# A change to a kernel

A Trainium2 kernel in raw Bass. Each change is traced through the code before it is run; then its result is given, and at the end why.

## The inputs

From the reference program:

~~~python
D_MODEL = 1024
BATCH = 1
SEQ = 1024
DEPTH = 2
DEC_BATCH = 8
DEC_SEQ = 8
PAST_LEN = 8192
PAGE_SIZE = 128
N_EVEN = (DEPTH + 1) // 2
N_ODD = DEPTH // 2
HG_HEADS = 4
HG_KDIM = 128
HG_VDIM = D_MODEL // 2 // HG_HEADS
HG_QDIM = HG_HEADS * HG_KDIM
HG_WIDTH = HG_HEADS * HG_VDIM
MLA_HEADS = 4
QK_NOPE = 128
QK_ROPE = 64
V_HEAD = 128
Q_LORA = 384
KV_LORA = 256
LAT_DIM = KV_LORA + QK_ROPE
MLA_WIDTH = MLA_HEADS * V_HEAD
MLA_SCALE = (QK_NOPE + QK_ROPE) ** -0.5
ROPE_THETA = 10000.0
Q_BLOCK = 128
NEG_BIG = -1e30
TINY = 1e-30
GLA_HEADS = 4
GLA_KEY = D_MODEL // 2
GLA_VAL = D_MODEL
GLA_HK = GLA_KEY // GLA_HEADS
GLA_HV = GLA_VAL // GLA_HEADS
GATE_RANK = 16
GATE_TAU = 16.0
D_FF = 4 * D_MODEL
CHUNK = 64
EPS = 1e-6
EVEN_SPLIT = [HG_QDIM, HG_QDIM, HG_WIDTH, HG_WIDTH, Q_LORA, KV_LORA, QK_ROPE]
EVEN_COLS = sum(EVEN_SPLIT)
ODD_SPLIT = [GLA_KEY, GLA_KEY, GLA_VAL, GLA_VAL, GATE_RANK]
ODD_COLS = sum(ODD_SPLIT)
kernel_name = 'hybrid_hgrn2_mla_gla_decode_step'
~~~

The reference program's inputs, by name, type and shape:

~~~text
x_prompt: float32 [1, 1024, 1024]
x_sample: float32 [8, 8, 1024]
cache_mla: float32 [1, 640, 128, 320]
state_hgrn: float32 [1, 8, 4, 128, 128]
state_gla: float32 [1, 8, 4, 128, 256]
page_table: int32 [8, 64]
norm_mix: float32 [2, 1024]
norm_mlp: float32 [2, 1024]
norm_final: float32 [1024]
w_in_even: float32 [1, 1024, 2752]
lower_bounds: float32 [1, 512]
hgrn_norm: float32 [1, 128]
q_norm: float32 [1, 384]
w_uq: float32 [1, 384, 768]
kv_norm: float32 [1, 256]
w_uk: float32 [1, 4, 256, 128]
w_uv: float32 [1, 4, 256, 128]
w_out_even: float32 [1, 1024, 1024]
w_in_odd: float32 [1, 1024, 3088]
w_alpha2: float32 [1, 16, 512]
b_alpha: float32 [1, 512]
gla_norm: float32 [1, 256]
w_out_odd: float32 [1, 1024, 1024]
w_up: float32 [2, 1024, 4096]
w_down: float32 [2, 4096, 1024]
~~~

## The kernel

This version passes the check below. Parts that the changes do not touch are left out, as marked.

~~~python
from contextlib import ExitStack
import numpy as np
import concourse.bass as bass
from concourse import mybir
F32 = mybir.dt.float32
F32R = mybir.dt.float32r
I32 = mybir.dt.int32
ACT = mybir.ActivationFunctionType
ALU = mybir.AluOpType
AX = mybir.AxisListType
P = 128
D = 1024
KD = D // P
SEQ = 1024
NB, TS = 8, 8
NS = NB * TS
T = SEQ + NS
HEADS = 4
CHUNKS = [(0, 384), (384, 352), (736, 352)]
NC = len(CHUNKS)
# ... lines 21 to 51 left out
    def sem(self, name):
        self.sems.append(self.nc.alloc_semaphore(f"{self.name}_{name}"))
        return self.sems[-1]
    def block(self):
        return self.stack.enter_context(self.nc.Block())
def r32(ap):
    return ap.bitcast(F32)
def mm3(pe, out, w_hi, w_lo, x_hi, x_lo, first, last):
# ... lines 60 to 65 stand in the diff
def load_stage(nc, K, following):
    with Stage(nc, "load") as s:
        xin = s.sb("xin", [P, 2, D])
        tp = [s.ps(f"tp{i}", [P, 4, P]) for i in range(4)]
        const_in, ident_in, xin_in = s.sem("const_in"), s.sem("ident_in"), [s.sem("xin_in0"), s.sem("xin_in1")]
        xin_used, turned, following_in = s.sem("xin_used"), s.sem("turned"), s.sem("following_in")
        copied_lo, copied_hi = s.sem("copied_lo"), s.sem("copied_hi")
        block = s.block()
        xp, xs = K.x_prompt, K.x_sample
        @block.sync
        def _(sp):
            sp.dma_start(K.ident[:], K.c_ident).then_inc(ident_in, 16)
# ... lines 78 to 88 left out
        def _(pool):
            pool.memset(K.ones[:], 1.0)
            pool.memset(K.eps[:], EPS)
            with nc.allow_non_contiguous_dma(reason="a column of each norm weight, once"):
# ... lines 93 to 96 left out
        def _(pe):
            def turn(tile, i, rows):
                for half in range(2):
                    pe.wait_ge(copied_lo if half == 0 else copied_hi, tile + 1)
                    for k in range(4):
                        c = (4 * half + k) * P
                        last = pe.transpose(tp[2 * i + half][:, k, 0:rows], xin[0:rows, i, c:c + P],
                                            K.ident[0:rows, 0:rows])
                    last.then_inc(turned, 1)
            pe.wait_ge(ident_in, 16)
            with pe.Fori(0, 4) as j:
                for i in range(2):
                    pe.wait_ge(xin_in[i], j * 16 + 16)
# ... lines 110 to 115 stand in the diff
            with eng.Fori(0, 4) as j:
                for i in range(2):
                    eng.wait_ge(turned, j * 4 + (2 * i + half + 1))
                    copy(dst[:, :, bass.ds(j * 2 * P + i * P, P)], tp[2 * i + half][:]).then_inc(copied, 1)
                    if half:
                        eng.sem_inc(xin_used, 1)
            eng.wait_ge(turned, 17 + half)
            copy(dst[:, :, SEQ:T], tp[half][:, :, 0:NS]).then_inc(copied, 1)
# ... lines 124 to 127 left out
        def _(dve):
            copy_out(dve, lambda o, x: dve.tensor_copy(o, x), 1, copied_hi)
def store_stage(nc, K):
    with Stage(nc, "store") as s:
        y, sq = s.sb("y", [P, 4, D]), s.sb("sq", [P, D])
        mean, root, rstd = s.sb("mean", [P, 9]), s.sb("root", [P, 9]), s.sb("rstd", [P, 9])
        weight = s.sb("weight", [P, D])
        tp = [s.ps(f"tp{i}", [P, D]) for i in range(4)]
# ... lines 136 to 144 left out
        def _(pe):
            for tile in range(TILES):
                if tile >= 4:
                    pe.wait_ge(normed, tile - 3)
                for k in range(KD):
                    last = pe.transpose(tp[tile % 4][0:rows(tile), k * P:(k + 1) * P],
                                        K.xT[:, k, tile * P:tile * P + rows(tile)], K.ident[:])
                last.then_inc(turned, 1)
        @block.scalar
        def _(act):
            for tile in range(TILES):
# ... lines 156 to 159 left out
                act.activation(sq[0:n], tp[tile % 4][0:n], ACT.Square, accum_out=mean[0:n, tile:tile + 1]).then_inc(squared, 1)
                act.wait_ge(squared, tile + 1)
                act.activation(root[0:n, tile:tile + 1], mean[0:n, tile:tile + 1], ACT.Sqrt, scale=1.0 / D,
                               bias=K.eps[0:n, 0:1]).then_inc(rooted, 1)
        @block.vector
        def _(dve):
            dve.wait_ge(weight_in, 16)
            for tile in range(TILES):
# ... lines 168 to 173 left out
                dve.scalar_tensor_tensor(out=y[0:n, tile % 4, :], in0=tp[tile % 4][0:n], scalar=rstd[0:n, tile:tile + 1],
# ... lines 175 to 184 left out
class Norm:
    SUMS = [(0, 512), (512, 512), (1024, NS)]
    def __init__(self, s, K, sq=None):
        self.K = K
        self.sq = s.sb("sq", [P, 2, T]) if sq is None else sq
        self.acc, self.rstd = s.sb("acc", [P, T]), s.sb("rstd", [P, T])
        self.psum = [s.ps("sum0", [P, 512]), s.ps("sum1", [P, 512])]
        self.squared, self.sq_used = s.sem("squared"), s.sem("sq_used")
        self.mean_in, self.logged, self.rstd_ready = s.sem("mean_in"), s.sem("logged"), s.sem("rstd_ready")
# ... lines 194 to 205 left out
    def pe(self, pe):
        pe.wait_ge(self.sq_used, KD - 1)
        for c, (t0, tn) in enumerate(self.SUMS):
            if c == 2:
                pe.wait_ge(self.logged, 1)
            out = self.psum[c % 2][:, 0:tn]
            pe.matmul(out, self.K.ones[:], self.acc[:, t0:t0 + tn], start=True, stop=True).then_inc(self.mean_in, 1)
    def act_rstd(self, act):
        for c, (t0, tn) in enumerate(self.SUMS):
            act.wait_ge(self.mean_in, c + 1)
            act.activation(self.rstd[:, t0:t0 + tn], self.psum[c % 2][:, 0:tn], ACT.Ln,
                           scale=1.0 / D, bias=self.K.eps[:, 0:1]).then_inc(self.logged, 1)
        act.wait_ge(self.logged, len(self.SUMS))
        act.activation(self.rstd[:], self.rstd[:], ACT.Exp, scale=-0.5).then_inc(self.rstd_ready, 1)
def split_x(K, norm, x_hi, x_lo):
    def high(act, k, done):
        act.activation(x_hi[:, k, :], K.xT[:, k, :], ACT.Copy, scale=K.norms[:, norm, k:k + 1]).then_inc(done, 1)
    def low(dve, k, done):
        dve.scalar_tensor_tensor(out=x_lo[:, k, :], in0=K.xT[:, k, :], scalar=K.norms[:, norm, k:k + 1],
# ... lines 225 to 243 left out
def first_two_groups(pe, bank, w, x_hi, x_lo, first, xlo_done, summed, norm):
    LAG = 2
    for step in range(KD + LAG):
# ... lines 247 to 260 left out
        if norm is not None and step == KD - 1:
            norm.pe(pe)
def mlp_stage(nc, K, name, norm, w_up, w_down, following):
    UP, DOWN = 4, KD
    blocks = FF // (UP * P)
    with Stage(nc, name) as s:
# ... lines 267 to 270 left out
        bank = [[s.ps(f"bank{i}{c}", [P, 512]) for c in range(NC)] for i in range(2)]
        n = Norm(s, K)
        rstd = n.rstd
        high, low_x = split_x(K, norm, x_hi, x_lo)
# ... lines 275 to 396 left out
        def _(pe):
# ... lines 398 to 411 left out
            def down(j, d):
# ... lines 413 to 428 left out
                        t0, tn = CHUNKS[c]
                        last = mm3(pe, bank[i][c][:, 0:tn], w[0][:, f, :], w[1][:, f, :],
                                   a_hi[:, f, t0:t0 + tn], a_lo[:, f, t0:t0 + tn], f == 0, f == UP - 1)
                    if d:
                        last.then_inc(down_summed, 1)
                if d == 0:
                    for c, (t0, tn) in enumerate(CHUNKS):
                        f = UP - 1
# ... lines 437 to 442 stand in the diff
                up(0, u)
            for d in range(DOWN):
                down(0, d)
            with pe.Fori(1, blocks) as j:
                for u in range(UP):
# ... lines 448 to 453 stand in the diff
    N = len(GROUPS)
    BASE = dict(q=Z_Q, f=Z_F, i=Z_I, g=Z_G, cq=Z_CQ, ckv=Z_CKV, kr=Z_KR)
    at = {name: g for g, name in enumerate(GROUPS)}
    LATENT = range(at["cq", 0], at["kr", 0] + 1)
    STORED = [g for g in range(N) if g not in LATENT]
    SUM_Q, SUM_KV = at["ckv", 0], at["f", 0]
    FORM_Q, FORM_KV = at["ckv", 1], at["f", 1]
    def column(g):
        return BASE[GROUPS[g][0]] + GROUPS[g][1] * P
    with Stage(nc, "even") as s:
# ... lines 464 to 466 left out
        bank = [[s.ps(f"bank{i}{c}", [P, 512]) for c in range(NC)] for i in range(2)]
        zout, norm = s.sb("zout", [P, 2, T]), Norm(s, K)
        norm_q, norm_kv = s.sb("norm_q", [P, 3]), s.sb("norm_kv", [P, 2])
        rstd = norm.rstd
# ... lines 471 to 478 left out
        lat_squared, lat_added, lat_mean, lat_logged, lat_rstd, lat_normed = (s.sem(n) for n in (
            "lat_squared", "lat_added", "lat_mean", "lat_logged", "lat_rstd", "lat_normed"))
# ... lines 481 to 483 left out
        LATENTS = dict(q=(0, 3, Q_LORA, norm_q), kv=(3, 2, KV_LORA, norm_kv))
# ... lines 485 to 525 left out
        def _(act):
# ... lines 527 to 535 left out
            def squares(n, name):
                slot, count, _, _ = LATENTS[name]
                for k in range(count):
# ... lines 539 to 543 left out
                    out = norm.sq[:, k % 2, :] if k else sums[n]
                    act.activation(out, K.xT[:, slot + k, :], ACT.Square).then_inc(lat_squared, 1)
            def root(n, name):
                _, _, size, _ = LATENTS[name]
                for c, (t0, tn) in enumerate(Norm.SUMS):
                    act.wait_ge(lat_mean, 3 * n + c + 1)
                    act.activation(sums[n][:, t0:t0 + tn], norm.psum[c % 2][:, 0:tn], ACT.Ln, scale=1.0 / size,
                                   bias=K.eps[:, 0:1]).then_inc(lat_logged, 1)
                act.wait_ge(lat_logged, 3 * n + 3)
# ... lines 553 to 560 left out
            norm.act_squares(act)
            norm.act_rstd(act)
# ... lines 563 to 573 left out
        def _(dve):
# ... lines 575 to 579 left out
            norm.dve_sum(dve)
            dve.wait_ge(norm.rstd_ready, 1)
# ... lines 582 to 594 left out
            def add_squares(n, name):
                _, count, _, _ = LATENTS[name]
                for k in range(1, count):
# ... lines 598 to 600 left out
                    dve.tensor_tensor(sums[n], sums[n], norm.sq[:, k % 2, :], ALU.add).then_inc(lat_added, 1)
            def normalise(n, name):
                slot, count, _, weight = LATENTS[name]
                dve.wait_ge(lat_rstd, n + 1)
                dve.wait_ge(weight_in, 48)
                for k in range(count):
# ... lines 607 to 620 left out
        def _(pool):
            with nc.allow_non_contiguous_dma(reason="a column of each norm weight, once"):
                pool.dma_start(norm_q[:], K.q_norm[0].rearrange("(k p) -> p k", p=P)).then_inc(weight_in, 16)
                pool.dma_start(norm_kv[:], K.kv_norm[0].rearrange("(k p) -> p k", p=P)).then_inc(weight_in, 16)
                pool.dma_start(M.lb[:, 0, :], K.lower_bounds[0].rearrange("(h p) -> p h", p=P)).then_inc(weight_in, 16)
            def split(g):
                i = g % 2
                pool.wait_ge(hi_done, g + 1)
                pool.tensor_tensor(w_lo[:, i, :, :], raw[i], r32(w_hi[:, i, :, :]), ALU.subtract).then_inc(lo_done, 1)
            pool.wait_ge(lo_done, 1)
            for g in range(1, N):
                split(g)
# ... lines 633 to 638 stand in the diff
                pe.wait_ge(lo_done, g + 1)
                for c, (t0, tn) in enumerate(CHUNKS):
                    pe.wait_ge(evacuated, 3 * g + c + 1)
                    for k in range(KD):
                        last = mm3(pe, bank[i][c][:, 0:tn], w_hi[:, i, k, :], w_lo[:, i, k, :],
                                   x_hi[:, k, t0:t0 + tn], x_lo[:, k, t0:t0 + tn], k == 0, k == KD - 1)
                    last.then_inc(summed, 1)
            def mean(n, name):
                pe.wait_ge(lat_added, (2, 3)[n])
                if n == 0:
                    pe.wait_ge(norm.logged, len(Norm.SUMS))
                for c, (t0, tn) in enumerate(Norm.SUMS):
                    m = 3 * n + c
                    if m >= 2:
                        pe.wait_ge(lat_logged, m - 1)
                    pe.matmul(norm.psum[c % 2][:, 0:tn], K.ones[:], sums[n][:, t0:t0 + tn], start=True, stop=True
                              ).then_inc(lat_mean, 1)
            for g in range(2, N):
                group(g)
                if g == SUM_Q + 1:
# ... lines 659 to 664 stand in the diff
        uses = [(("rot", 2, c), "D") for c in range(NC)]
        uses += [(("wt", h), "A") for h in range(HEADS)]
        uses += [(("kn", n), "AD"[n % 2]) for n in range(8)]
        for g in (4, 5, 0, 1, 2, 3):
            uses += [(("q", g, c), "A") for c in range(NC)]
            if g in (5, 0):
                uses += [(("rot", 0 if g == 5 else 1, c), "D") for c in range(NC)]
        uses += [(("v", n), "DA"[n % 2]) for n in range(8)]
# ... lines 673 to 682 left out
    with Stage(nc, "latent") as s:
# ... lines 684 to 719 left out
        def _(pe):
# ... lines 721 to 738 left out
            for h in range(HEADS):
                b = bank(("wt", h))
                for k in range(2):
                    last = pe.transpose(b[:, k * P:(k + 1) * P], M.wuk[:, 2 * h + k, :], K.ident[:])
# ... lines 743 to 763 left out
            for n in range(9):
                b, rows = bank(("rows", n)), (P if n < 8 else NS)
                for k in range(2):
                    pe.transpose(b[0:rows, k * P:(k + 1) * P], M.ckv[:, k, n * P:n * P + rows], K.ident[:])
                pe.transpose(b[0:rows, KV_LORA:LAT], M.kpe[0:ROPE, n * P:n * P + rows], K.ident[0:ROPE, 0:ROPE]
# ... lines 769 to 876 left out
def prompt_attention_stage(nc, K, M):
    TILES = [(h, qt) for h in range(HEADS) for qt in (range(8) if h % 2 == 0 else range(7, -1, -1))]
    N = len(TILES)
# ... lines 880 to 885 left out
    with Stage(nc, "pattn") as s:
# ... lines 887 to 891 left out
        S = [s.ps(f"S{i}", [P, SEQ]) for i in range(2)]
        PT = s.ps("PT", [P, 8, P])
        O = [s.ps(f"O{i}", [P, 512]) for i in range(2)]
        q_swapped = s.sem("q_swapped")
        scored, masked, topped, ntopped = s.sem("scored"), s.sem("masked"), s.sem("topped"), s.sem("ntopped")
        expd, inverted, p_ready, turned = s.sem("expd"), s.sem("inverted"), s.sem("p_ready"), s.sem("turned")
# ... lines 898 to 937 left out
        def _(dve):
            def soften(n):
                (h, qt), x = TILES[n], n % 2
                dve.wait_ge(scored, n + 1)
                d = S[x][:, qt * P:(qt + 1) * P]
                dve.tensor_tensor(d, d, diag[:], ALU.add).then_inc(masked, 1)
                dve.wait_ge(masked, n + 1)
                dve.tensor_reduce(top[:, x:x + 1], S[x][:, 0:(qt + 1) * P], AX.X, ALU.max).then_inc(topped, 1)
                dve.wait_ge(topped, n + 1)
                dve.tensor_scalar(ntop[:, x:x + 1], top[:, x:x + 1], -SCALE, None, ALU.mult).then_inc(ntopped, 1)
            def divide(n):
                (h, qt), x = TILES[n], n % 2
                dve.wait_ge(expd, n + 1)
# ... lines 951 to 961 left out
            def running_sum():
# ... lines 963 to 966 left out
                dve.tensor_tensor_scan(K.xT[:, M.HB, :], K.xT[:, 7, :], logf, 0.0, ALU.mult, ALU.add)
# ... lines 968 to 976 left out
        def _(act):
            def softmax(n):
# ... lines 979 to 982 left out
                act.activation(p[:, x, 0:(qt + 1) * P], S[x][:, 0:(qt + 1) * P], ACT.Exp, bias=ntop[:, x:x + 1],
                               scale=SCALE, accum_out=den[:, x:x + 1]).then_inc(expd, 1)
# ... lines 985 to 1010 left out
        def _(pe):
            def score(n):
                (h, qt), x = TILES[n], n % 2
                if n >= 2:
                    pe.wait_ge(expd, n - 1)
# ... lines 1016 to 1018 left out
                for k0, kn in chunks:
                    pe.matmul(S[x][:, k0:k0 + kn], M.qn[:, h, qt * P:(qt + 1) * P], M.kn[:, h, k0:k0 + kn],
                              start=True, stop=False)
                own = h % 2
                for c, (k0, kn) in enumerate(chunks):
# ... lines 1024 to 1029 left out
                    last = pe.matmul(S[x][:, k0:k0 + kn], turned_q, M.kpe[of, k0:k0 + kn], start=False, stop=True)
                last.then_inc(scored, 1)
            def turn(n):
# ... lines 1033 to 1038 left out
                for k in range(qt + 1):
                    last = pe.transpose(PT[:, k, :], p[:, x, k * P:(k + 1) * P], K.ident[:])
# ... lines 1041 to 1047 left out
                    pe.wait_ge(o_out, n - 1)
                for k in range(qt + 1):
                    last = pe.matmul(O[x][:, 0:P], M.v[:, k, h * P:(h + 1) * P], pT[:, x, k, :], start=(k == 0), stop=(k == qt))
                last.then_inc(valued, 1)
            score(0)
            for n in range(N):
                if n + 1 < N:
                    score(n + 1)
                turn(n)
# ... lines 1057 to 1062 stand in the diff
    STEPS = NB * PAGES // (GR * BL)
    PER = STEPS // NB
    GROUPS = STEPS * GR
    RING = 12
    KT = 4
    UNITS = 10
    ACT_UNITS, DVE_UNITS = (0, 2, 4, 5, 7, 8, 9), (1, 3, 6)
    FORMS = (0, 1, 2, 2, 3, 4)
    ROWF = BL * LAT
    place = [(n % 2) * 2 + n // 2 for n in range(BL)]
    C = SEQ // P
# ... lines 1074 to 1076 left out
    def banks_in_order():
        uses = [(("k", 0, u), "D" if u in DVE_UNITS else "A") for u in range(UNITS)]
        def of_slot(slot):
            for h in range(HEADS):
# ... lines 1081 to 1089 left out
                if own == 17:
                    uses.append((("S", h, 0), "D"))
                    uses.extend((("m", h, c), "A") for c in range(NC))
                    uses.append((("S", h, 1), "D"))
# ... lines 1094 to 1109 left out
    with Stage(nc, "mix") as s:
# ... lines 1111 to 1120 left out
        hq, logf, hk, hb, soft, q_dec = (K.xT[:, i, :] for i in (M.HQ, M.LOGF, M.HK, M.HB, 4, 5))
# ... lines 1122 to 1134 left out
        S, O, HB = s.ps("S", [P, 512]), s.ps("O", [P, 512]), s.ps("HB", [P, C, P])
# ... lines 1136 to 1141 left out
        scored, gm_made, topped, expd, rescaled = (s.sem(n) for n in ("scored", "gm_made", "topped", "expd", "rescaled"))
# ... lines 1143 to 1151 left out
        q_silu, q_ready, logged, clamped, b_made, k_diff, expb_out, k_decay = (s.sem(n) for n in (
            "q_silu", "q_ready", "logged", "clamped", "b_made", "k_diff", "expb_out", "k_decay"))
# ... lines 1154 to 1175 left out
        def emptied(name):
# ... lines 1177 to 1179 left out
            if kind == "S":
# ... lines 1181 to 1233 left out
        def _(pool):
            with nc.allow_non_contiguous_dma(reason="norm weights, once"):
# ... lines 1236 to 1260 left out
            def own_values(h):
                pool.wait_ge(*emptied(("v", h, 2)))
                if h:
                    pool.wait_ge(*filled(("S", h - 1, 1)))
# ... lines 1265 to 1293 left out
        def _(pe):
# ... lines 1295 to 1298 left out
            def turn_keys(step, u):
# ... lines 1300 to 1306 left out
                for i in range(4):
                    col = (i % 2) * 2 * LAT + part_of * P
                    end = pe.transpose(b[:, i * P:(i + 1) * P], latents(step, 2 * side + i // 2)[:, col:col + P], K.ident[:])
                end.then_inc(turned, 1)
            def score(step):
# ... lines 1312 to 1314 left out
                if step:
                    pe.wait_ge(expd, step)
                for f, part_of in enumerate(FORMS):
                    odd = f // 3
                    for j in range(GR):
                        end = pe.matmul(S[j * Q:(j + 1) * Q, odd * 256:(odd + 1) * 256], q[:, f, b, :],
# ... lines 1321 to 1323 left out
            def turn_p(step):
                b = bank(("p", step))
                pe.wait_ge(expd, step + 1)
                for n in range(BL):
                    end = pe.transpose(b[:, n * P:(n + 1) * P], p[:, n * P:(n + 1) * P], K.ident[:])
# ... lines 1329 to 1341 left out
            def turn_tokens(h, kind, src):
                for g in range(3):
                    b = bank((kind, h, g))
                    for i in range(4 if g < 2 else 1):
                        t0 = (4 * g + i) * P
                        tn = min(P, T - t0)
                        end = pe.transpose(b[0:tn, i * P:(i + 1) * P], src[:, t0:t0 + tn], K.ident[:])
                    end.then_inc(turned, 1)
            def level(h, li):
# ... lines 1351 to 1360 left out
                for c in range(C):
                    t = slice(c * P, (c + 1) * P)
                    end = pe.matmul(HB[:, c, :], first[:, t], second[:, t], start=True, stop=True)
# ... lines 1364 to 1376 left out
            def head_values(h):
# ... lines 1378 to 1380 left out
                for c in range(C):
                    end = pe.matmul(HB[:, c, :], v_tok[:, c, :], a[:, c, :], start=True, stop=(c == 0))
                    if c:
                        end = pe.matmul(HB[:, c, :], state[:, c - 1, :], q_dec[:, c * P:(c + 1) * P], start=False, stop=True)
# ... lines 1385 to 1393 left out
            def head_end(h):
                def sample_update(j):
                    b = bank(("S", h, j))
# ... lines 1397 to 1424 left out
            for b in range(NB):
                for c, w in ((0, P), (1, P), (2, ROPE)):
                    k = M.ckv_new[:, c, :] if c < 2 else M.kpe_new[0:ROPE, :]
                    end = pe.matmul(S[0:Q, b * NS:(b + 1) * NS], M.qs[0:w, c, b, :, :].rearrange("p h t -> p (h t)"), k,
# ... lines 1429 to 1452 left out
        def _(act):
# ... lines 1454 to 1458 left out
            def exponentials(step):
# ... lines 1460 to 1463 left out
                act.activation(p[:], S[:], ACT.Exp, bias=nm[:, step:step + 1], scale=SCALE,
                               accum_out=sums[:, step:step + 1]).then_inc(expd, 1)
# ... lines 1466 to 1493 left out
            def log_gate(h):
                act.wait_ge(f_clamped, h)
                act.activation(logf, logf, ACT.Ln).then_inc(logged, 1)
# ... lines 1497 to 1523 left out
            def copy_decayed_keys(h):
                if h:
                    act.wait_ge(*filled(("S", h - 1, 1)))
                copy_tokens(h, "d", k_tok)
            def head_out(h):
                act.wait_ge(a_out, L * h + L)
                act.wait_ge(h_valued, 2 * h + 1)
                act.activation(ho[:, 0:SEQ], HB[:].rearrange("p c t -> p (c t)"), ACT.Copy)
                act.activation(sq[:, 0:SEQ], HB[:].rearrange("p c t -> p (c t)"), ACT.Square)
# ... lines 1533 to 1604 left out
        def _(dve):
# ... lines 1606 to 1610 left out
            def maxima(step):
# ... lines 1612 to 1614 left out
                dve.tensor_reduce(out[:, col], S[:], AX.X, ALU.max).then_inc(gm_made, 1)
# ... lines 1616 to 1641 left out
            def running_sum(h):
                dve.wait_ge(logged, h)
# ... lines 1644 to 1683 left out
            def keep(h, li):
                dve.wait_ge(paired, L * h + li + 1)
                if li == 0:
                    if h:
                        dve.wait_ge(h_valued, 2 * h)
                    for g in range(2):
                        dve.copy_predicated(a[:, 4 * g:4 * g + 4, :], levels[:, 0:1, :].broadcast_to([P, 4, P]),
                                            HB[:, 4 * g:4 * g + 4, :])
# ... lines 1692 to 1696 left out
                end = dve.copy_predicated(
                    a[:, 0:C, :].rearrange("p c (n m) -> p c n m", m=2 * d)[:, :, :, d:2 * d],
                    half(levels[:, li, :], d, True).unsqueeze(1).broadcast_to([P, C, n, d]),
                    HB[:].rearrange("p c (n m) -> p c n m", m=2 * d)[:, :, :, d:2 * d])
# ... lines 1701 to 1719 left out
            def sample_states(h):
                dve.wait_ge(h_valued, 2 * h + 2)
                for j in range(2):
                    dve.wait_ge(*filled(("S", h, j)))
                    b = bank_of(("S", h, j))
# ... lines 1725 to 1773 left out
            dve.tensor_tensor(fold[:], K.ident[:, 0:Q], K.ident[:, Q:2 * Q], ALU.add).then_inc(fold_made, 1)
            for n in (2, 3):
                dve.wait_ge(fold_made, n - 1)
                dve.tensor_tensor(fold[:], fold[:], K.ident[:, n * Q:(n + 1) * Q], ALU.add).then_inc(fold_made, 1)
# ... lines 1778 to 1781 left out
            dve.tensor_tensor(sn, S[0:Q, :].rearrange("p (b t) -> p b t", b=NB), newmask, ALU.add).then_inc(sn_masked, 1)
# ... lines 1783 to 1808 left out
def odd_stage(nc, K, G, following):
# ... lines 1810 to 1813 left out
    N = len(GROUPS)
# ... lines 1815 to 1818 left out
    ZB, DB = 6, 4
# ... lines 1820 to 1842 left out
    with Stage(nc, "odd") as s:
# ... lines 1844 to 1846 left out
        bank = [[s.ps(f"bank{i}{c}", [P, 512]) for c in range(NC)] for i in range(2)]
        zout, norm = s.sb("zout", [P, ZB, T]), Norm(s, K, G.f[:, 0:2, :])
# ... lines 1849 to 1851 left out
        rstd, a1 = norm.rstd, norm.acc
        forms = [G.f[:, i, :] for i in range(DB)]
        logits = norm.psum
# ... lines 1855 to 1860 left out
        gate_in, starts_in, logit_made, biased = (s.sem(n) for n in ("gate_in", "starts_in", "logit_made", "biased"))
# ... lines 1862 to 1931 left out
        def _(act):
# ... lines 1933 to 1939 left out
            def add_bias():
                act.wait_ge(gate_in, 32)
                for h in range(HEADS):
                    for c, (t0, tn) in enumerate(CHUNKS):
                        act.wait_ge(logit_made, NC * h + c + 1)
                        act.activation(b[:, h, t0:t0 + tn], logits[(NC * h + c) % 2][:, 0:tn], ACT.Identity,
                                       bias=bias[:, h:h + 1]).then_inc(biased, 1)
# ... lines 1947 to 1965 left out
            norm.act_squares(act)
            norm.act_rstd(act)
            for g in range(2, N + 1):
# ... lines 1969 to 1972 left out
                if g == LOGITS_AFTER + 2:
                    for h in range(HEADS):
                        act.wait_ge(biased, NC * h + NC)
# ... lines 1976 to 1985 left out
        def _(dve):
# ... lines 1987 to 1991 left out
            norm.dve_sum(dve)
            dve.wait_ge(norm.rstd_ready, 1)
# ... lines 1994 to 2023 left out
            def scale(h, n):
# ... lines 2025 to 2031 left out
                if n == Q_DEC:
                    C = SEQ // P
# ... lines 2034 to 2070 left out
                                   blocks[:, :, m - 1:m].broadcast_to([P, w // (2 * m), 2 * m]), ALU.subtract
                                   ).then_inc(diffed, 1)
            pool.wait_ge(lo_done, 1)
            split(1)
            for g in range(2, N + 1):
                if g < N:
                    split(g)
                for f in forms_of(g - 1):
                    difference(*f)
# ... lines 2080 to 2085 stand in the diff
                pe.wait_ge(lo_done, g + 1)
                for c, (t0, tn) in enumerate(CHUNKS):
                    pe.wait_ge(evacuated, 3 * g + c + 1)
                    for k in range(KD):
                        last = mm3(pe, bank[i][c][0:w, 0:tn], w_hi[:, i, k, 0:w], w_lo[:, i, k, 0:w],
                                   x_hi[:, k, t0:t0 + tn], x_lo[:, k, t0:t0 + tn], k == 0, k == KD - 1)
                    last.then_inc(summed, 1)
            def gate_logits():
                pe.wait_ge(gate_in, 32)
                pe.wait_ge(norm.logged, len(norm.SUMS))
                pe.wait_ge(evacuated, 3 * GATE + 9)
                for h in range(HEADS):
                    for c, (t0, tn) in enumerate(CHUNKS):
                        n = NC * h + c
                        if n >= 2:
                            pe.wait_ge(biased, n - 1)
                        pe.matmul(logits[n % 2][:, 0:tn], w2[:, h * P:(h + 1) * P], a1[0:GATE_RANK, t0:t0 + tn],
                                  start=True, stop=True).then_inc(logit_made, 1)
            for g in range(2, N):
# ... lines 2105 to 2110 stand in the diff
    C = SEQ // P
    L, LS = len(LEVELS) + 1, 4
    ITEMS, FB, RB = L + 1, G.FB, 5
    K_DEC, Q_DEC = len(LEVELS), len(LEVELS) + 1
    UC = 512 // V
    SLOTS = L
    def value_slot(p, part):
        return part if p < HEADS else part + 2
# ... lines 2119 to 2124 left out
    def banks_in_order():
        uses = []
        for p in range(HEADS + 1):
            for i in range(SLOTS):
# ... lines 2129 to 2134 left out
                if p and i == update_slot(p):
                    uses.extend((("S", p - 1, j), "D") for j in range(4))
# ... lines 2137 to 2150 left out
    with Stage(nc, "gla") as s:
# ... lines 2152 to 2161 left out
        HB, PB = s.ps("HB", [P, C, P]), s.ps("PB", [P, 512])
# ... lines 2163 to 2252 left out
        def _(pool):
            with nc.allow_non_contiguous_dma(reason="norm weights, once"):
# ... lines 2255 to 2258 left out
            def own_values(h):
                pool.wait_ge(own4_made, 1)
                wait_read(pool, ("v", h, 4))
                if h:
                    wait_filled(pool, ("S", h - 1, 3))
# ... lines 2264 to 2291 left out
        def _(pe):
# ... lines 2293 to 2296 left out
            def level(h, li):
# ... lines 2298 to 2306 left out
                for c in range(C):
                    t = slice(c * P, (c + 1) * P)
                    end = pe.matmul(HB[:, c, :], first[:, t], second[:, t], start=True, stop=True)
# ... lines 2310 to 2312 left out
            def turn_keys(h):
                pe.wait_ge(k_in, 16 * h + 16)
                for g in range(3):
                    b = bank(("k", h, g))
                    for n in range(4 if g < 2 else 1):
                        t0 = (4 * g + n) * P
                        tn = min(P, T - t0)
                        end = pe.transpose(b[0:tn, n * P:(n + 1) * P], k_dec[:, t0:t0 + tn], K.ident[:])
                    end.then_inc(filled, 1)
            def turn_values(h):
                pe.wait_ge(v_in, 16 * h + 16)
                for g in range(5):
                    b = bank(("v", h, g))
                    for n in range(4 if g < 4 else 2):
# ... lines 2327 to 2329 left out
                        end = pe.transpose(b[0:tn, n * P:(n + 1) * P], v[:, vc, t0:t0 + tn], K.ident[:])
# ... lines 2331 to 2366 left out
            def sample_updates(h):
                pe.wait_ge(own_made, h + 1)
                for j in range(4):
                    b, m, g = bank(("S", h, j)), j // 2, j % 2
# ... lines 2371 to 2378 left out
            for p in range(HEADS + 1):
                for i in range(SLOTS):
# ... lines 2381 to 2385 left out
                        sample_values(p - 1)
                    if p < HEADS and i == slot_of("k", p):
                        turn_keys(p)
                    if p and i == update_slot(p):
                        sample_updates(p - 1)
                    if p < HEADS and i == slot_of("v", p):
                        turn_values(p)
                    if 0 < p < HEADS and i == 6:
# ... lines 2394 to 2399 stand in the diff
                vc, side = part // 2, part % 2
                b, t = bank_of(("o", h, part)), slice(side * 512, side * 512 + 512)
                wait_filled(act, ("o", h, part))
                if part == 0 and 0 < h < HEADS - 1:
                    wait_filled(act, ("m", h - 1, NC - 1))
                if part == 0 and 2 <= h < HEADS - 1:
                    act.wait_ge(final, VC * (h - 1))
                act.activation(o_of(h)[:, vc, t], b[:], ACT.Copy).then_inc(o_read, 1)
# ... lines 2408 to 2417 left out
            def copy_keys(h):
                for g in range(3):
                    wait_filled(act, ("k", h, g))
                    if h and g == 2:
                        wait_filled(act, ("S", h - 1, 3))
# ... lines 2423 to 2467 left out
        def _(dve):
            def keep(h, li):
                dve.wait_ge(paired, L * h + li + 1)
                a_h = a[:, h % 2, :, :]
                if li == 0:
# ... lines 2473 to 2476 left out
                    for g in range(2):
                        dve.copy_predicated(a_h[:, 4 * g:4 * g + 4, :], levels[:, 0:1, :].broadcast_to([P, 4, P]),
                                            HB[:, 4 * g:4 * g + 4, :])
# ... lines 2480 to 2484 left out
                end = dve.copy_predicated(
                    a_h[:, 0:C, :].rearrange("p c (n m) -> p c n m", m=2 * d)[:, :, :, d:2 * d],
                    half(levels[:, li, :], d, True).unsqueeze(1).broadcast_to([P, C, n, d]),
                    HB[:].rearrange("p c (n m) -> p c n m", m=2 * d)[:, :, :, d:2 * d])
# ... lines 2489 to 2510 left out
            def sample_states(h):
                wait_filled(dve, ("os", h, 0))
                for j in range(4):
                    wait_filled(dve, ("S", h, j))
                    m, g = j // 2, j % 2
                    for n in range(2):
                        bi = 4 * g + 2 * m + n
                        end = dve.scalar_tensor_tensor(out=s0[:, h % 2, bi, :], in0=s0[:, h % 2, bi, :],
                                                       scalar=last_dec[:, h, C + bi:C + bi + 1],
                                                       in1=bank_of(("S", h, j))[:, n * V:(n + 1) * V], op0=ALU.mult, op1=ALU.add)
# ... lines 2521 to 2547 left out
def even_out_stage(nc, K, M, following):
    N, GR = KD, 4
# ... lines 2550 to 2552 left out
    def count(g, c):
        return ORDER.index((g, c)) + 1 if g < 2 else 3 * g + c + 1
    with Stage(nc, "evenout") as s:
# ... lines 2556 to 2563 left out
        bank = [[s.ps(f"bank{i}{c}", [P, 512]) for c in range(NC)] for i in range(2)]
        A, B = s.ps("A", [P, 512]), s.ps("B", [P, 512])
# ... lines 2566 to 2608 left out
        def _(act):
            def high(k):
                act.activation(x_hi[:, k, columns(k)], K.xT[:, SLOT[k], columns(k)], ACT.Copy).then_inc(xhi_done, 1)
            def split(g):
                act.wait_ge(raw_in[g % 2], 16 * (g // 2 + g % 2))
                if g >= 2:
                    act.wait_ge(summed, max(count(g - 2, c) for c in range(NC)))
# ... lines 2616 to 2637 left out
        def _(dve):
# ... lines 2639 to 2672 left out
            dve.tensor_copy(pnT[:].rearrange("t b q -> t (b q)"), B[0:NS, 0:NB * Q]).then_inc(pn_out, 1)
            low(3)
            dve.wait_ge(joined, 1)
            dve.tensor_copy(ot[:, 1, :], B[:, 0:KV_LORA]).then_inc(joined_out, 1)
            low(4)
            dve.wait_ge(ot_made, 1)
            dve.tensor_copy(outT[:, 1, :, :].rearrange("p h (b t) -> p b h t", b=NB),
                            B[:, 0:NB * Q].rearrange("p (b h t) -> p b h t", b=NB, h=HEADS)).then_inc(ot_out, 1)
# ... lines 2681 to 2685 left out
            for g, c in ORDER + [(g, c) for g in range(2, N) for c in range(NC)]:
                t0, tn = CHUNKS[c]
                dve.wait_ge(summed, count(g, c))
# ... lines 2689 to 2691 left out
        def _(pe):
# ... lines 2693 to 2700 left out
                    pe.wait_ge(*((first.half_lo, 1) if g == 0 else (lo_done, 2)))
                if g == 0 and k == 4:
                    pe.wait_ge(lo_done, 1)
                if g == 0:
                    pe.wait_ge(xlo_done, k + 1)
                for c in range(NC if k < HEADS else NC - 1):
                    products(g, c, k)
            pe.transpose(A[0:NB, 0:P], M.m[:, ends], K.ident[:])
# ... lines 2709 to 2714 stand in the diff
            pe.transpose(A[:, 0:NB], weight[:, 0:P], K.ident[0:NB, 0:NB])
            pe.transpose(A[0:Q, 256:256 + NB], weight[:, P:P + Q], K.ident[0:NB, 0:NB]).then_inc(back_turned, 1)
            early(0, 1)
            pe.wait_ge(pn_shared, 1)
            for b in range(NB):
                end = pe.transpose(B[0:NS, b * Q:(b + 1) * Q], M.pn[:, b, :], K.ident[0:Q, 0:Q])
            end.then_inc(pn_turned, 1)
            early(0, 2)
# ... lines 2723 to 2725 left out
            for r, to in enumerate((A, B)):
# ... lines 2727 to 2736 left out
            for c, to in enumerate((A, B)):
                for r in range(2):
                    end = pe.transpose(to[:, r * P:(r + 1) * P], ot[:, r, c * P:(c + 1) * P], K.ident[:])
# ... lines 2740 to 2750 left out
                early(1, k)
            pe.wait_ge(xlo_done, KD + 1)
            for g in range(2):
                for k in range(HEADS, KD):
                    products(g, NC - 1, k)
            for g in range(2, N):
                pe.wait_ge(lo_done, g + 1)
                for c in range(NC):
# ... lines 2759 to 2764 stand in the diff
    with Stage(nc, "oddout") as s:
        x_hi, x_lo = s.sb("x_hi", [P, KD, T], F32R), s.sb("x_lo", [P, KD, T], F32R)
        raw = [K.first[:].rearrange("p (k n) -> p k n", n=P), s.sb("raw", [P, KD, P])[:]]
        w_hi, w_lo = s.sb("w_hi", [P, 2, KD, P], F32R), s.sb("w_lo", [P, 2, KD, P], F32R)
        bank = [[s.ps(f"bank{i}{c}", [P, 512]) for c in range(NC)] for i in range(2)]
        mean = [s.ps("mean0", [P, 512]), s.ps("mean1", [P, 512])]
        raw_in = [s.sem("raw_in0"), s.sem("raw_in1")]
        hi_done, lo_done = s.sem("hi_done"), s.sem("lo_done")
        summed, evacuated = s.sem("summed"), s.sem("evacuated")
        xhi_done, xlo_done, x_back, following_in = (s.sem(n) for n in ("xhi_done", "xlo_done", "x_back", "following_in"))
        o_summed, mean_made, logged, rstd_out, normed, final = (s.sem(n) for n in (
            "o_summed", "mean_made", "logged", "rstd_out", "normed", "final"))
# ... lines 2777 to 2809 left out
        def _(act):
# ... lines 2811 to 2822 left out
            for c, (t0, tn) in enumerate(CHUNKS):
                act.wait_ge(mean_made, c + 1)
                act.activation(G.rstd[:, t0:t0 + tn], mean[c % 2][:, 0:tn], ACT.Ln, scale=1.0 / V, bias=K.eps[:, 0:1]
                               ).then_inc(logged, 1)
                if c == 1:
                    high(2)
            act.wait_ge(logged, NC)
# ... lines 2830 to 2858 left out
                    dve.tensor_tensor(K.xT[:, g, t0:t0 + tn], K.xT[:, g, t0:t0 + tn], bank[g % 2][c][:, 0:tn], ALU.add
                                      ).then_inc(evacuated, 1)
        @block.tensor
        def _(pe):
            def means():
                pe.wait_ge(o_summed, 1)
                for c, (t0, tn) in enumerate(CHUNKS):
                    if c == 2:
# ... lines 2867 to 2872 stand in the diff
                    if not 0 <= k < KD:
                        continue
                    if k == 0:
                        pe.wait_ge(*((first.half_lo, 1) if g == 0 else (lo_done, 2)))
                    if g == 0 and k == 4:
                        pe.wait_ge(lo_done, 1)
                    if g == 0:
                        pe.wait_ge(xlo_done, k + 1)
# ... lines 2881 to 2884 left out
                            last.then_inc(summed, 1)
                if step == 0:
                    means()
            for g in range(2, N):
                pe.wait_ge(lo_done, g + 1)
                for c, (t0, tn) in enumerate(CHUNKS):
                    pe.wait_ge(evacuated, 3 * (g - 2) + c + 1)
                    for k in range(KD):
# ... lines 2893 to 2898 stand in the diff
        def keep(on, name, shape, dt=F32):
            return on.enter_context(nc.sbuf_tensor(f"mla_{name}", shape, dt))
        M.wuv, M.rows_new = keep(stack, "wuv", [P, 2, HEADS, P]), keep(stack, "rows_new", [NS, LAT])
        M.ckv_new, M.kpe_new = keep(stack, "ckv_new", [P, 2, NS]), keep(stack, "kpe_new", [P, NS])
        M.qs = keep(stack, "qs", [P, 3, NB, HEADS, TS])
        M.AHEAD = 4
        M.HQ, M.LOGF, M.HK, M.HB, M.SIG = 0, 1, 2, 3, 6
        M.lb = keep(stack, "lb", [P, 5, HEADS])
# ... lines 2907 to 2924 left out
def second_mixer(nc, K, between, following):
    with ExitStack() as stack:
        G = Kit()
# ... lines 2928 to 2939 left out
def program(nc, K):
    with ExitStack() as stack:
        def keep(name, shape, dt=F32):
            return stack.enter_context(nc.sbuf_tensor(name, shape, dt))
        K.xT = keep("xT", [P, KD, T])
        K.ident, K.ones = keep("ident", [P, P]), keep("ones", [P, P])
        K.norms, K.eps = keep("norms", [P, 4, KD]), keep("eps", [P, 1])
        K.first = keep("first", [P, KD * P])
# ... lines 2948 to 2985 left out
    K = Kit()
    K.x_prompt, K.x_sample = a["x_prompt"][0], a["x_sample"].rearrange("b t d -> (b t) d")
    K.cache, K.page_table = a["cache_mla"][0], a["page_table"].rearrange("(a b) p -> a (b p)", a=1)
    K.state_hgrn, K.state_gla = a["state_hgrn"], a["state_gla"]
    K.norm_mix, K.norm_mlp, K.norm_final = a["norm_mix"], a["norm_mlp"], a["norm_final"]
    K.w_in_even, K.w_out_even, K.w_in_odd, K.w_out_odd = a["w_in_even"], a["w_out_even"], a["w_in_odd"], a["w_out_odd"]
    K.w_up, K.w_down, K.w_uq, K.w_uk, K.w_uv = a["w_up"], a["w_down"], a["w_uq"], a["w_uk"], a["w_uv"]
    K.q_norm, K.kv_norm, K.hgrn_norm, K.gla_norm = a["q_norm"], a["kv_norm"], a["hgrn_norm"], a["gla_norm"]
    K.lower_bounds, K.w_alpha2, K.b_alpha = a["lower_bounds"], a["w_alpha2"], a["b_alpha"]
    K.c_ident, K.c_cos, K.c_sin, K.c_rot, K.c_causal = a["c_ident"], a["c_cos"], a["c_sin"], a["c_rot"], a["c_causal"]
    K.c_newmask, K.c_levels, K.c_starts, K.c_own = a["c_newmask"], a["c_levels"], a["c_starts"], a["c_own"]
    K.c_unit = a["c_unit"]
    K.z = nc.dram_tensor("projections", [Z_ROWS, T], F32, kind="Internal").ap()
    K.mix = nc.dram_tensor("mixed", [D, T], F32, kind="Internal").ap()
    K.forms = nc.dram_tensor("forms", [HEADS, len(LEVELS) + 2, P, T], F32, kind="Internal").ap()
    K.x_save = nc.dram_tensor("residual", [P, KD, T], F32, kind="Internal").ap()
    K.y_prompt, K.y_sample = o["y_prompt"][0], o["y_sample"].rearrange("b t d -> (b t) d")
    K.rows_prompt = o["mla_rows_prompt"][0, 0]
    K.rows_sample = o["mla_rows_sample"][0].rearrange("b t c -> (b t) c")
    K.hgrn_prompt, K.hgrn_sample = o["hgrn_state_prompt"][0, 0], o["hgrn_state_sample"][0]
    K.gla_prompt, K.gla_sample = o["gla_state_prompt"][0, 0], o["gla_state_sample"][0]
# ... lines 3007 to 3018 left out
~~~

## The check

Each version is built for the chip and then run in the instruction-level simulator with its race detector on. The run must end, and the outputs must be finite and agree with the reference within bounds. A version can fail by a data race, a semaphore race, a deadlock, NaN or inf, wrong values, a read of memory that it has not written, or a refusal by the build. The simulator fills memory that was never written with NaN and refuses most reads of bytes that still belong to an earlier tile.

## Change 1, to the kernel above

~~~diff
--- before.py
+++ after.py
@@ -60,6 +60,9 @@
     pe.matmul(out, w_hi, x_hi, start=first, stop=False)
     pe.matmul(out, w_hi, x_lo, start=False, stop=False)
     return pe.matmul(out, w_lo, x_hi, start=False, stop=last)
+def keep_running(pe, K, bank, count):
+    for _ in range(count):
+        pe.matmul(bank[:, 0:P], K.ident[:], K.ident[:], start=True, stop=True)
 def wait_apart(eng, sem, value, spare):
     eng.wait_ge(sem, value)
     eng.sem_inc(spare, 1)
@@ -110,6 +113,8 @@
                     turn(j * 2 + i, i, P)
             pe.wait_ge(xin_in[0], 5 * 16)
             turn(8, 0, NS)
+            pe.wait_ge(copied_hi, 10)
+            keep_running(pe, K, tp[3][:, 0, :], 4)
         def copy_out(eng, copy, half, copied):
             eng.sem_inc(copied, 2)
             dst = K.xT[:, 4 * half:4 * half + 4, :]
@@ -437,6 +442,7 @@
                         pe.wait_ge(alo_done, j * UPC + (NC * f + c + 3))
                         mm3(pe, bank[i][c][:, 0:tn], w[0][:, f, :], w[1][:, f, :],
                             a_hi[:, f, t0:t0 + tn], a_lo[:, f, t0:t0 + tn], False, True).then_inc(down_summed, 1)
+            keep_running(pe, K, n.psum[0], 8)
             first_two_groups(pe, bank, lambda i: [w[:, i, :].rearrange("p (k n) -> p k n", k=KD) for w in (w_hi, w_lo)],
                              x_hi, x_lo, first_tile, xlo_done, up_summed, n)
             for u in range(2, UP):
@@ -448,6 +454,8 @@
                     up(j, u)
                 for d in range(DOWN):
                     down(j, d)
+            pe.wait_ge(n.logged, len(n.SUMS))
+            keep_running(pe, K, n.psum[0], 4)
 def even_stage(nc, K, M, following):
     GROUPS = [("q", i) for i in range(HEADS)] + [("cq", i) for i in range(3)] + [("ckv", i) for i in range(2)] + [("kr", 0)]
     GROUPS += [(kind, i) for kind in "fig" for i in range(HEADS)]
@@ -633,6 +641,7 @@
         @block.tensor
         def _(pe):
             pe.sem_inc(evacuated, 6)
+            keep_running(pe, K, norm.psum[0], 8)
             first_two_groups(pe, bank, lambda i: (w_hi[:, i], w_lo[:, i]), x_hi, x_lo, first, xlo_done, summed, norm)
             def group(g):
                 i = g % 2
@@ -659,6 +668,8 @@
                     mean(0, "q")
                 if g == SUM_KV + 1:
                     mean(1, "kv")
+            pe.wait_ge(lat_logged, 6)
+            keep_running(pe, K, norm.psum[0], 16)
 def latent_stage(nc, K, M):
     RB = 8
     def banks_in_order():
@@ -1057,6 +1068,8 @@
                 if n:
                     value(n - 1)
             value(N - 1)
+            pe.wait_ge(expd, N)
+            keep_running(pe, K, S[0], 12)
 def even_mix_stage(nc, K, M):
     Q = HEADS * TS
     GR, BL = 4, 4
@@ -2080,6 +2093,7 @@
         @block.tensor
         def _(pe):
             pe.sem_inc(evacuated, 6)
+            keep_running(pe, K, norm.psum[0], 8)
             first_two_groups(pe, bank, lambda i: (w_hi[:, i], w_lo[:, i]), x_hi, x_lo, first, xlo_done, summed, norm)
             def group(g):
                 i, w = g % 2, cols(g)
@@ -2105,6 +2119,8 @@
                 group(g)
                 if g == LOGITS_AFTER:
                     gate_logits()
+            pe.wait_ge(biased, NC * HEADS)
+            keep_running(pe, K, logits[0], 14)
 def gla_stage(nc, K, G):
     VC = 2
     V = VC * P
@@ -2394,6 +2410,7 @@
                         means(p - 1)
                     if p < HEADS and i == slot_of("U", p):
                         chunk_states(p)
+            keep_running(pe, K, HB[:, 0, :], 6)
         @block.scalar
         def _(act):
             def value_out(h, part):
@@ -2709,6 +2726,7 @@
             pe.transpose(A[0:NB, P:P + Q], M.m_new[:], K.ident[0:Q, 0:Q])
             pe.transpose(A[0:NB, 256:256 + P], M.den[:, ends], K.ident[:])
             pe.transpose(A[0:NB, 256 + P:256 + P + Q], M.den_new[:], K.ident[0:Q, 0:Q]).then_inc(last_turned, 1)
+            keep_running(pe, K, B, 8)
             early(0, 0)
             pe.wait_ge(weighed, 3)
             pe.wait_ge(last_out, 1)
@@ -2759,6 +2777,7 @@
                     pe.wait_ge(evacuated, count(g - 2, c))
                     for k in range(KD):
                         products(g, c, k)
+            keep_running(pe, K, B, 4)
 def odd_out_stage(nc, K, G, following):
     N, VC, LAST = KD, 2, 6
     V = VC * P
@@ -2867,6 +2886,7 @@
                         pe.wait_ge(logged, 1)
                     pe.matmul(mean[c % 2][:, 0:tn], K.ones[:], G.last_sq[:, 0, t0:t0 + tn], start=True, stop=True
                               ).then_inc(mean_made, 1)
+            keep_running(pe, K, mean[0], 8)
             LAG = 2
             for step in range(KD + LAG):
                 for g, k in ((0, step), (1, step - LAG)):
@@ -2893,6 +2913,8 @@
                         last = mm3(pe, bank[g % 2][c][:, 0:tn], w_hi[:, g % 2, k, :], w_lo[:, g % 2, k, :],
                                    x_hi[:, k, t0:t0 + tn], x_lo[:, k, t0:t0 + tn], k == 0, k == KD - 1)
                     last.then_inc(summed, 1)
+            pe.wait_ge(logged, NC)
+            keep_running(pe, K, mean[0], 4)
 def first_mixers(nc, K, between, following):
     with ExitStack() as stack:
         M = Kit()
~~~

### Trace

1. Hunks in order.
- New helper `keep_running(pe, K, bank, count)`: `count` fp32 matmuls of `K.ident` by `K.ident` into `bank[:, 0:P]`, each `start=True, stop=True`, with no increment.
- load: wait `copied_hi >= 10`, then 4 into `tp[3][:, 0, :]`.
- mlp: 8 into `n.psum[0]` before the first groups. After the Fori, wait `n.logged >= 3`, then 4 into the same bank.
- even: 8 into `norm.psum[0]` at the start. At the end, wait `lat_logged >= 6`, then 16.
- pattn: wait `expd >= N`, then 12 into `S[0]`.
- odd: 8 into `norm.psum[0]` at the start. At the end, wait `biased >= NC * HEADS`, then 14 into `logits[0]`.
- gla: 6 into `HB[:, 0, :]` at the end, no new wait.
- evenout: 8 into `B` after `last_turned`, and 4 into `B` at the end, no new wait.
- oddout: 8 into `mean[0]` at the start. At the end, wait `logged >= NC`, then 4.

2. Helper operands. `K.ident` is `[P, P]` F32 in SBUF, stationary and moving, and the output is 128 fp32 columns, 512 bytes of one bank. That has the form of `pe.matmul(out, self.K.ones[:], self.acc[...])`, fp32 by fp32 into PSUM, within the limit of 512 columns. `tp[3][:, 0, :]` and `HB[:, 0, :]` are `[P, 128]`, so `[:, 0:P]` takes the whole view. `S[0]` is `[P, 1024]` and the slice lies in its first bank. The name is at module level and every call passes `pe, K`, which are in scope. No allocation is added.

3. Is `K.ident` written before each read? In load, `pe.wait_ge(ident_in, 16)` stands before the transposes and hence before the new calls. Later stages run after that load block, and some of them already transpose with the same tensor. No printed line writes it again.

4. Load: does `copied_hi >= 10` cover the last read of `tp[3]`? `copy_out` starts with `eng.sem_inc(copied, 2)`. Tile 0 takes it to 3, tile 1 to 4, tile 6 to 9, tile 7 to 10. Bank `tp[2 * i + half]` with i=1, half=1 is `tp[3]`, used by tiles 1, 3, 5, 7. Tile 8 copies from `tp[half]`, which is `tp[1]`, and takes the count to 11. So 10 means that tile 7's read is complete. Could the wait hang? DVE's tile 7 copy waits `turned >= 3*4 + (2 + 1 + 1) = 16`. PE has issued all 18 increments before the new wait, so it ends. Tile 8's copy may run beside the dummies, but on `tp[1]`, another bank.

5. Norm start cases (mlp, even, odd). The dummies write `psum[0]` first in the stage. Does anything read it before `norm.pe` rewrites it? `act_rstd` reads after `mean_in >= 1`, and that increment sits on the real matmul with `start=True`, later on the same PE queue. The Trainium skill's tensor engine page states that MATMULs start and complete in program order, so the real sum is last to land. The whole range `0:512` is overwritten, and `first_mm` clears the bits. The accumulations of the two groups use the separate `bank[i][c]` tensors, so no open group loses its bits.

6. mlp end. `logged` receives one increment per entry of `SUMS`, three in all. The readers of `psum[0]` are c=0 and c=2; the third increment sits on the c=2 read. The wait of 3 therefore covers both. The norm runs once in the first groups, before the Fori, so the count is reached. Lines inside `down` are partly left out, but the printed products go to `bank[i][c]`.

7. even end. `mean(n, name)` writes `norm.psum[c % 2]` for n=0, 1, and `root` increments `lat_logged` once per read: values 1, 2, 3, then 4, 5, 6. The last read of bank 0 is n=1, c=2, value 6. Does the wait come before its producers can progress? `mean(0, "q")` and `mean(1, "kv")` are called inside the group loop ahead of the wait, so ACT has all six matmuls it needs. The earlier norm reads of bank 0 were closed by `pe.wait_ge(norm.logged, len(Norm.SUMS))` for n=0.

8. pattn. `HEADS` is 4 with 8 tiles each, so N=32. `expd` rises once per `softmax(n)`, on the Exp that reads `S[x]`. `S[0]` serves even n, the last being 30. Value 32 covers both. DVE's mask and maximum of S feed `ntop`, which that Exp uses as bias; `score` reuses S on the same rule, `pe.wait_ge(expd, n - 1)`. `value(31)` already consumes probabilities made after Exp 31, so no cycle forms. `PT` and `O` are other tensors.

9. odd end. `gate_logits` makes n = 0..11 into `logits[n % 2]`, and `add_bias` increments `biased` for each, 12 in all. `NC * HEADS` is 3·4 = 12. Bank 0 is last read at n=10, value 11, so 12 covers it. `gate_logits` is called in the loop before this wait. The norm's own reads are covered by its `pe.wait_ge(norm.logged, len(norm.SUMS))`.

10. oddout. The call after `means` is defined sits at the level of `LAG = 2`, outside the function. `means()` runs at step 0 and rewrites `mean[0]` from PE in order before `mean_made`. At the end c=2 reads `mean[0]` and takes `logged` to 3 = NC. ACT's reads are preceded only by work that PE has already supplied. Both calls close.

11. gla, no wait. Can DVE still be reading `HB` in `keep(3, L - 1)` when the dummies run? The printed HB writes are in `level(h, li)`, and the HB reads are in `keep`, which makes `a[:, h % 2]`. The loop runs `p` up to `HEADS`, one trip beyond the last head. In that trip come `sample_values(3)`, the updates of head 3 and, by the "o" banks, the value products of head 3. The value products and `sample_values(3)` need `a` of head 3, whose final write is the very `copy_predicated` that reads HB at the last level. A wait on that copy before the value product is also a completed read of HB. The waiting line lies among 2331 to 2366, left out; the data dependence itself requires it in a passing kernel. No printed line shows another reader of HB in this stage, and PB is a separate tensor.

12. evenout start. Both the 8 dummies and every later product into `B` are PE writes in order. DVE's first printed read of B is the `pnT` copy, of rows written by the `pn_turned` transposes after the dummies. `A`, which other engines read after `last_turned`, is a different bank. No printed reader of B precedes `pn_turned`.

13. evenout end. B's printed readers on DVE are the `pnT` copy, the `ot` copy and the `outT` copy that increments `ot_out`. Is the last one ordered before the dummies? `outT` feeds the value product on PE, in lines 2740 to 2750, left out. Then PE executes `pe.wait_ge(xlo_done, KD + 1)`, whose ninth increment stands for the sample columns made from that product. Any evacuation of the product from A or B must be complete before those columns can be split. The later `evacuated` waits put PE further behind. This closes by data dependence, with the exact waits unseen.

14. Stage ends. The dummies carry no increment. Does the next stage's use of the same bank race with them? The load stage's last copy increments `copied` to 11 with no printed wait, so such leftovers exist already and the end of the block must order them. Every new wait reads a semaphore raised by one engine only, and is reached at its final count or, in load, at a count one increment fixes. No semaphore race appears.

15. Weighing. No certain fault was found. The riskiest access is the unguarded write of `HB[:, 0, :]` at the end of gla, closed by head 3's values needing the last `keep`. The end of evenout is second, closed by `pe.wait_ge(xlo_done, KD + 1)`. The forecast is that the version passes, with the remaining doubt in the omitted lines of those two stages.

Verdict before the run: it passes the check (chance of passing: 87 in 100).

### Result

The version passed the check. It also gave the right result on a Trainium2 chip.

## Why change 1 passed

A near version failed with a data race:

~~~text
PsumBankConflict: PSUM bank conflict (core 0): PE WRITE(load_tp3) and the earlier DVE READ(load_tp3) both use PSUM bank 3, partitions 0-31, and nothing orders them: the earlier instruction is DVE instruction #8 and engine PE is only synchronized with DVE instructions through #7.
Prior Instruction I-216 : DVE TensorCopy out=[dt.float32@xT_set:R[DVE_tmp_221][[8704, 128], [1088, 4], [1, 128]]] in=[dt.float32@load_tp3_set:[[512, 128], [1, 512]]]  update:S[load_copied_hi]++1
[cut]
~~~

From that version to this one:

~~~diff
--- before.py
+++ after.py
@@ -114,4 +114,5 @@
             pe.wait_ge(xin_in[0], 5 * 16)
             turn(8, 0, NS)
+            pe.wait_ge(copied_hi, 10)
             keep_running(pe, K, tp[3][:, 0, :], 4)
         def copy_out(eng, copy, half, copied):
~~~

No instruction reads the values that the dummies write, so the danger is the last reader of the bank they reuse. In load that bank is `tp[3]`, filled at `tp[2 * i + half]` with `i = 1`, `half = 1`, last for tile 7, and copied out by DVE. `copied_hi` starts at 2 through `eng.sem_inc(copied, 2)`, and each DVE copy adds 1, so tile 7's copy brings 10.

Before the dummies PE runs `turn(8, 0, NS)`, whose second half waits `tile + 1`, that is 9. This proves only seven copies, tiles 0 to 6. Without the added line PE may therefore write while the eighth copy reads. The near version's message says exactly this: `PE WRITE(load_tp3)` against an earlier `DVE READ(load_tp3)`, instruction #8, with PE synchronized "only" through #7. The line that differs, `pe.wait_ge(copied_hi, 10)`, orders that copy.

The rule comes from the message, and the Trainium skill's PSUM page agrees: two engines on one bank and quadrant at once raise `PSUM_COLLISION`, so each bank needs a semaphore guard. DVE's copy of tile 7 needs `turned` at 16, which PE has already supplied, so the wait ends. The near version on a chip: not run.

The trace in hindsight. The forecast was right, and step 4 decided it: tile 7 is the last user of `tp[3]` and its copy raises `copied_hi` to 10. Recounting gives the same 16, 18, 10 and 11. Steps 6 to 10 also recount: 3, 6, 32, 12 and 3.



Steps 11 and 13 rested on left-out lines: the waits that order head 3's last `keep` before the gla dummies, and those behind `pe.wait_ge(xlo_done, KD + 1)` in evenout. The pass settles that the checker found no conflict at either place; which lines protect them is likely as argued but not shown. Step 14 leaned on the end of the block for ordering between stages, and the pass fits that.

To carry over. When matmuls with unused results are added into an existing PSUM bank, find that bank's last reader and count the semaphore, starting increments included, to the value that only that read's completion reaches; an earlier wait for a neighbouring bank may stop one short.
